# A change to a kernel

A Trainium2 kernel in Tile. Each change is traced through the code before it is run; then its result is given, and at the end why.

## The inputs

From the reference program:

~~~python
D_MODEL = 1024
BATCH = 1
SEQ = 512
DEPTH = 2
DEC_BATCH = 1
DEC_SEQ = 512
PAST_LEN = 128
HEAD_DIM = 64
ATTN_PATTERNS = ((128, 1), (512, 4), (2048, 16))
N_PATTERNS = len(ATTN_PATTERNS)
ATTN_HEADS_PER_GROUP = 4
N_ATTN_HEADS = N_PATTERNS * ATTN_HEADS_PER_GROUP
ATTN_WIDTH = N_ATTN_HEADS * HEAD_DIM
ATTN_OUT = ATTN_HEADS_PER_GROUP * HEAD_DIM
ALIBI_MAX_EXP = 8.0
HYENA_WIDTH = D_MODEL // 4
HYENA_BANDS = 16
HYENA_EMB = 2 * HYENA_BANDS + 1
HYENA_FFN = 64
HYENA_TARGET = 1e-2
HYENA_FAST_DECAY = 0.3
HYENA_SLOW_DECAY = 1.5
IN_PROJ_WIDTH = 3 * ATTN_WIDTH + 3 * HYENA_WIDTH
MIX_OUT_WIDTH = ATTN_OUT + HYENA_WIDTH
RWKV_HEAD = 64
RWKV_HEADS = D_MODEL // RWKV_HEAD
DECAY_LORA = max(32, int(round(1.8 * D_MODEL ** 0.5 / 32)) * 32)
AAA_LORA = max(32, int(round(1.8 * D_MODEL ** 0.5 / 32)) * 32)
GATE_LORA = max(32, int(round(0.6 * D_MODEL ** 0.8 / 32)) * 32)
D_FF = ((8 * D_MODEL) // 3 + 127) // 128 * 128
RMS_EPS = 1e-6
GN_EPS = 64e-5
~~~

The reference program's inputs, by name, type and shape:

~~~text
x_prompt: float32 [1, 512, 1024]
x_sample: float32 [1, 512, 1024]
c_prompt: float32 [1, 1024]
c_sample: float32 [1, 1024]
l0_ada_w: float32 [1024, 6144]
l0_ada_b: float32 [6144]
l0_norm1: float32 [1024]
l0_norm2: float32 [1024]
l0_w_in: float32 [1024, 3072]
l0_short_w: float32 [3, 768]
l0_short_b: float32 [768]
l0_filt_w1: float32 [33, 64]
l0_filt_b1: float32 [64]
l0_filt_w2: float32 [64, 64]
l0_filt_b2: float32 [64]
l0_filt_w3: float32 [64, 64]
l0_filt_b3: float32 [64]
l0_filt_w4: float32 [64, 512]
l0_filt_freq: float32 [64]
l0_filt_bias: float32 [256]
l0_w_out: float32 [512, 1024]
l0_ffn_up: float32 [1024, 5632]
l0_ffn_conv_w: float32 [3, 2816]
l0_ffn_conv_b: float32 [2816]
l0_ffn_down: float32 [2816, 1024]
l1_ada_w: float32 [1024, 6144]
l1_ada_b: float32 [6144]
l1_norm1: float32 [1024]
l1_norm2: float32 [1024]
l1_mu: float32 [6, 1024]
l1_w_r: float32 [1024, 1024]
l1_w_k: float32 [1024, 1024]
l1_w_v: float32 [1024, 1024]
l1_w_o: float32 [1024, 1024]
l1_w0: float32 [2, 1024]
l1_w1: float32 [2, 1024, 64]
l1_w2: float32 [2, 64, 1024]
l1_a0: float32 [2, 1024]
l1_a1: float32 [2, 1024, 64]
l1_a2: float32 [2, 64, 1024]
l1_g1: float32 [1024, 160]
l1_g2: float32 [160, 1024]
l1_k_k: float32 [1024]
l1_k_a: float32 [1024]
l1_r_k: float32 [16, 64]
l1_ln_w: float32 [1024]
l1_ln_b: float32 [1024]
l1_ffn_up: float32 [1024, 5632]
l1_ffn_conv_w: float32 [3, 2816]
l1_ffn_conv_b: float32 [2816]
l1_ffn_down: float32 [2816, 1024]
final_norm: float32 [1024]
~~~

## The kernel

This version passes the check below. Parts that the changes do not touch are left out, as marked.

~~~python
import itertools
import math
from contextlib import ExitStack
import concourse.bass as bass
import concourse.tile as tile
from concourse import mybir
F32 = mybir.dt.float32
F32R = mybir.dt.float32r
AF = mybir.ActivationFunctionType
ALU = mybir.AluOpType
AX = mybir.AxisListType
PSUM = bass.MemoryType.PSUM
DRAM = bass.MemoryType.DRAM
D = 1024
L = 512
NS = 2
T = NS * L
KC = D // 128
DFF = 2816
NF = DFF // 128
NIN = 24
LORA = 64
GL = 160
C = 32
GRAIN, BEHIND = 1, True
SPLIT, WAVE = 2, 8
PW = [25, 40, 463, 20, 380, 20, 1800, 95, 50, 25, 10, 240, 21, 10, 435]
NCH = L // C
NPAIR = NCH // 2
VEC = {}
def _vec_layout():
    at = 0
    for name, n in (("adab0", 48), ("adab1", 48), ("n1_0", 8), ("n2_0", 8), ("n1_1", 8), ("n2_1", 8), ("fin", 8),
                    ("sw", 18), ("sb", 6), ("fbias", 2), ("cw0", 66), ("cb0", 22), ("cw1", 66), ("cb1", 22),
                    ("mu", 48), ("w0", 16), ("a0", 16), ("kk", 8), ("ka", 8), ("rk", 8), ("lnw", 8), ("lnb", 8),
                    ("fb1", 1), ("fb2", 1), ("fb3", 1), ("freq", 1), ("fw", 8), ("rest", 1)):
        VEC[name] = at
        at += n
    return at
NV = _vec_layout()
class K:
    def __init__(self, tc, a, outs):
        self.tc, self.nc, self.a, self.o = tc, tc.nc, a, outs
        self.ctx = ExitStack()
        self.side = ["left", "right"]
        self.grain, self.behind, self.last = KC, False, None
    def pool(self, name, bufs=1, space=None, ctx=None, side=None):
        kw = {} if space is None else {"space": space}
        if side:
            kw["side"] = side
        return (ctx or self.ctx).enter_context(self.tc.tile_pool(name=name, bufs=bufs, **kw))
    def ps(self, name="ps"):
        pool = self.psm[self.cur] or self.psl or self.psd
        return pool.tile([128, 512], F32, tag="pd" if pool is self.psd else "ps", name=name)
    def v(self, name, i=0, n=1):
        return self.vecs[:, VEC[name] + i:VEC[name] + i + n]
    def after(self, ins, prev):
        self.tc.add_manual_dep(ins.ins, prev.ins.name, mybir.DependencyInfo(mybir.DependencyClass.NoSync,
                               mybir.DependencyReason.DATA), reason="psum group order")
    def mm(self, *a, **k):
        return self.nc.tensor.matmul(*a, **k)
    def tr(self, *a, **k):
        return self.nc.tensor.transpose(*a, **k)
    @staticmethod
    def weave(*gens):
        live = [[0.0, g] for g in gens]
        while live:
            e = min(live, key=lambda e: e[0])
            r = next(e[1], None)
            if r is None:
                live.remove(e)
            else:
                e[0] += r + 1e-3
                yield r
    def load_w(self, src, nk, m=128, rows=128):
        nc = self.nc
        pool = self.wq.get(self.cur, self.wp)
        n = nk * m
        raw = self.wp.tile([128, 1024], F32, tag="wraw", bufs=2, name="wraw")[:rows, :n]
        nc.scalar.dma_start(raw, src)
        hi, lo = [], []
        for o in range(0, n, 512):
            w = min(512, n - o)
            h = pool.tile([128, 512], F32R, tag="whi", bufs=3, name="whi")[:rows, :w]
            nc.scalar.copy(h, raw[:, o:o + w])
            for p in range(0, w, 512):
                w2 = min(512, w - p)
                l = pool.tile([128, 512], F32R, tag="wlo", bufs=3, name="wlo")[:rows, :w2]
                nc.gpsimd.tensor_tensor(l, raw[:, o + p:o + p + w2], h[:, p:p + w2].bitcast(F32), ALU.subtract)
                lo += [l[:, i:i + m] for i in range(0, w2, m)]
            hi += [h[:, i:i + m] for i in range(0, w, m)]
        return hi, lo
    def mm3(self, out, w, x, first, last):
        nc = self.nc
        self.mm(out, w[0], x[0], start=first, stop=False)
        self.mm(out, w[0], x[1], start=False, stop=False)
        self.last = self.mm(out, w[1], x[0], start=False, stop=last)
    def dense(self, src, nk, xs, evac, m=128, before=()):
        wh, wl = self.load_w(src, nk, m)
        ps = self.psd.tile([128, 512], F32, tag="pd", name="pd")
        for k in range(nk):
            self.mm3(ps[:m], (wh[k], wl[k]), xs(k), k == 0, k == nk - 1)
            if (k + 1) % self.grain == 0 and k + 1 < nk:
                yield self.grain * 648
        yield from before
        evac(ps[:m])
        yield (nk % self.grain or self.grain) * 648
    def split(self, pool, src, shape, tag, bufs, hi_act=True, lo_eng=None):
        nc = self.nc
        hi = pool.tile(shape, F32R, tag=tag + "h", bufs=bufs, name=tag + "h")
        lo = pool.tile(shape, F32R, tag=tag + "l", bufs=bufs, name=tag + "l")
        if hi_act:
            nc.scalar.copy(hi, src)
        else:
            nc.vector.tensor_copy(hi, src)
        (lo_eng or nc.vector).tensor_tensor(lo, src, hi.bitcast(F32), ALU.subtract)
        return hi, lo
    def setup(self):
# ... lines 119 to 121 left out
        self.psd = self.pool("psd", bufs=3, space=PSUM)
        self.dp = self.pool("dram", space=DRAM)
        cp = self.cp
        self.cT = cp.tile([128, KC, NS], F32, name="cT")
        nc.scalar.dma_start(self.cT, a["cT"])
        self.vecs = cp.tile([128, NV], F32, name="vecs")
        nc.scalar.dma_start(self.vecs, a["vecs"])
        self.ident = cp.tile([128, 128], F32, name="ident")
        nc.scalar.dma_start(self.ident, a["ident"])
        self.ones = cp.tile([128, 128], F32, name="ones")
        nc.vector.memset(self.ones, 1.0)
        self.mhalf = cp.tile([128, 8], F32, name="mhalf")
        nc.vector.memset(self.mhalf, -0.5)
        self.rc = [cp.tile([128, 4], F32, name=f"rc{s}") for s in range(NS)]
        self.c0 = ExitStack()
        self.sc = self.pool("sc", ctx=self.c0, side="right").tile([128, KC, 32], F32, name="sc")
        nc.vector.memset(self.sc, 0.0)
        self.stp = self.pool("st", ctx=self.c0, side="right")
        self.c1 = ExitStack()
        self.hf = self.pool("hf", ctx=self.c1, side="right")
        self.small = []
        for n, shape in (("feat", [33, 512]), ("filt_w1", [33, 64]), ("filt_w2", [64, 64]), ("filt_w3", [64, 64])):
            t = self.hf.tile(shape, F32, name=n)
            nc.scalar.dma_start(t, a[n])
            self.small.append(t)
        sg = cp.tile([128, KC, NS], F32, name="sg")
        nc.scalar.activation(sg, self.cT, AF.Sigmoid)
        nc.vector.tensor_tensor(self.sc[:, :, 0:NS], sg, self.cT, ALU.mult)
        self.ada = [cp.tile([128, 48, NS], F32, name=f"ada{l}") for l in range(2)]
        self.A, self.psm, self.psl, self.at, self.wq = {}, {}, None, {}, {}
        self.r = [cp.tile([128, L], F32, name=f"r{s}") for s in range(NS)]
        sd = lambda n, shape: self.dp.tile(shape, F32, name=n)
# ... lines 154 to 157 left out
    def xsrc(self, i, s):
        return self.a["xT"][:, :, s * L:s * L + L] if i == 0 else self.xd[i, s]
    def ada_params(self, l, order, side):
        nc = self.nc
        for g in order:
            with ExitStack() as ctx:
                ap = self.pool(f"ada{l}{g}", bufs=1, ctx=ctx, side=side)
                ps = self.ps()
                for k in range(KC):
                    w = ap.tile([128, 4, 512], F32, tag="adaw", bufs=3, name="adaw")
# ... lines 168 to 172 left out
                m = ap.tile([128, 512], F32, tag="adam", name="adam")
# ... lines 174 to 183 left out
    def mod_cols(self, l, which):
        nc = self.nc
        o = 24 * which
        if (l, which) not in self.A:
            A = self.cp.tile([128, KC, NS], F32, name=f"A{l}{which}")
            nv = self.v(f"n{which + 1}_{l}", 0, 8)
            for s in range(NS):
                nc.vector.scalar_tensor_tensor(A[:, :, s], self.ada[l][:, o + 8:o + 16, s], 1.0, nv, ALU.add, ALU.mult)
            self.A[l, which] = A
        return self.A[l, which], self.ada[l][:, o:o + 8]
    def load_x(self, pool, i, s):
        x = [pool.tile([128, L], F32, name=f"x{c}") for c in range(KC)]
        for c in range(KC):
            self.nc.sync.dma_start(x[c], self.xsrc(i, s)[:, c])
        return x
    def stat_add(self, s, c, x, sq):
        nc = self.nc
        if c == 0:
            nc.scalar.activation(self.r[s], x, AF.Square)
        else:
            t = sq()
            nc.scalar.activation(t, x, AF.Square)
            nc.vector.tensor_tensor(self.r[s], self.r[s], t, ALU.add)
    def stat_end(self, s):
        nc = self.nc
        yield 3000
        ps = self.psd.tile([128, 512], F32, tag="pd", name="pd")
# ... lines 211 to 218 left out
        ps = self.psd.tile([128, 512], F32, tag="pd", name="pd")
        self.mm(ps, self.ones, self.r[s], start=True, stop=True)
        nc.scalar.copy(self.r[s], ps)
        yield 4000
    def modnorm(self, l, which, s, x, tmp, pool=None, keep=None):
        nc = self.nc
        A, B = self.mod_cols(l, which)
        hs = {}
        for c in range(KC):
            t = tmp.tile([128, L], F32, tag="nt", bufs=2, name="nt")
            nc.vector.tensor_tensor(t, x[c], self.r[s], ALU.mult)
            h = t if keep is None else keep(c)
            nc.scalar.activation(h, t, AF.Identity, bias=B[:, c, s:s + 1], scale=A[:, c, s:s + 1])
            if keep is None:
                hs[c] = self.split(pool, t, [128, L], f"h{c}", 1, lo_eng=nc.gpsimd if c % 2 else None)
        return hs
    def residual(self, pool, src, dst, l, row, s, m, ps):
        nc = self.nc
        t = pool.tile([128, L], F32, tag="res", bufs=2, name="res")
        nc.sync.dma_start(t, src[:, m])
        nc.vector.scalar_tensor_tensor(t, ps, self.ada[l][:, row + m, s:s + 1], t, ALU.mult, ALU.add)
        nc.sync.dma_start(dst[:, m], t)
        self.stat_add(s, m, t, lambda: pool.tile([128, L], F32, tag="sq", name="sq"))
    def dwconv(self, t, ps, w, b):
        nc = self.nc
        nc.scalar.activation(t, ps, AF.Identity, bias=b, scale=w(1))
        nc.vector.scalar_tensor_tensor(t[:, 1:], ps[:, :L - 1], w(0), t[:, 1:], ALU.mult, ALU.add)
        nc.vector.scalar_tensor_tensor(t[:, :L - 1], ps[:, 1:], w(2), t[:, :L - 1], ALU.mult, ALU.add)
    def ffn(self, l, s, groups=(4, 4, 4, 4, 3, 3)):
        nc, a, side = self.nc, self.a, self.side[s]
        G0 = max(groups)
        with ExitStack() as ctx:
# ... lines 251 to 262 left out
            for G in groups:
                mids = []
                for j in range(j0, j0 + G):
                    act = tp.tile([128, L], F32, tag="fa", bufs=2, name="fa")
                    def evac_a(ps, j=j, act=act):
                        self.dwconv(act, ps, lambda i: self.v(f"cw{l}", i * NF + j), self.v(f"cb{l}", j))
                        nc.scalar.activation(act, act, AF.Gelu_apprx_tanh)
                    def evac_g(ps, j=j, act=act):
                        nc.vector.tensor_tensor(act, act, ps, ALU.mult)
                        mids.append(self.split(mp, act, [128, L], "mid", G0))
                    yield from self.dense(a[f"up{l}"][j], KC, xs, evac_a)
                    yield from self.dense(a[f"up{l}"][NF + j], KC, xs, evac_g)
                for m in range(KC):
                    def evac_d(ps, m=m):
                        nc.vector.scalar_tensor_tensor(x[m], ps, self.ada[l][:, 40 + m, s:s + 1], x[m], ALU.mult, ALU.add)
                        if j0 + G == NF:
                            if l == 0:
                                nc.sync.dma_start(self.xd[2, s][:, m], x[m])
                            self.stat_add(s, m, x[m], lambda: tp.tile([128, L], F32, tag="fa", bufs=2, name="sq"))
# ... lines 282 to 289 left out
    def perm(self, ap, g, b):
        if g == 0:
            return ap[:, b * 128:b * 128 + 128]
        return ap.rearrange("p (i r) -> p r i", r=4)[:, b]
    def unperm(self, ap, g):
        return ap if g == 0 else ap.rearrange("p (i r) -> p r i", r=4)
    def unperm_src(self, ap, g):
        return ap if g == 0 else ap.rearrange("p (r i) -> p r i", r=4)
    def hyena_filter(self):
        nc, a, tp = self.nc, self.a, self.hf
        dc = tp.tile([128, 4, 512], F32, name="dc")
        df = tp.tile([128, 4, 512], F32, name="df")
        w4 = tp.tile([64, 512], F32, name="w4")
        win = tp.tile([128, 4, 256], F32, name="win")
# ... lines 304 to 306 left out
        fb = tp.tile([64, 3], F32, name="fb")
# ... lines 308 to 312 left out
        c1 = 6.28125
        c2 = float(math.floor((two_pi - c1) * 2 ** 21) / 2 ** 21)
        c3 = two_pi - c1 - c2
        MAGIC = 12582912.0
        for i, w in enumerate((w1, w2, w3)):
            ps = self.ps()
            self.mm(ps[:64], w, h, start=True, stop=True)
            z = tp.tile([64, 512], F32, tag="fz", name="fz")
            nc.scalar.activation(z, ps[:64], AF.Identity, bias=fb[:, i:i + 1], scale=fq)
            n = tp.tile([64, 512], F32, tag="fn", name="fn")
# ... lines 323 to 327 left out
            h = tp.tile([64, 512], F32, tag="fh", name="fh")
# ... lines 329 to 331 left out
        P = tp.tile([128, 4, 256], F32, name="P")
        Q = tp.tile([128, 4, 256], F32, name="Q")
        hw = tp.tile([128, 4, 2, 256], F32, name="hw")
# ... lines 335 to 344 left out
        one = tp.tile([128, 128], F32, name="one")
        nc.vector.memset(one, 1.0)
        ps = self.ps()
# ... lines 348 to 350 left out
        rn = tp.tile([128, 256], F32, name="rn")
# ... lines 352 to 355 left out
        alt = tp.tile([128, 4, 128], F32, name="alt")
# ... lines 357 to 359 left out
        F = tp.tile([128, 10, 256], F32, name="F")
        for part, (tab, src) in enumerate(((dc, P), (df, Q))):
            for f in range(4):
# ... lines 363 to 367 left out
                if special:
                    for t in range(4):
                        self.mm(ps[:, :256], alt[:, t], P[:, t], start=False, stop=t == 3)
                nc.vector.scalar_tensor_tensor(F[:, part * 4 + f], ps[:, :256], self.v("fw", part * 4 + f), rn, ALU.mult, ALU.mult)
                yield 4 * 430
        nc.vector.tensor_copy(F[:, 8], F[:, 0])
# ... lines 374 to 377 left out
        yield 0
        self.c1.close()
    def attention(self, s, hs, ap, op, then, early):
        nc, a = self.nc, self.a
        xs = lambda k: hs[k]
        nd = op.tile([128, 3, 4, 2, 4], F32, name="nd")
        z = op.tile([128, 516], F32, name="places")
        nc.sync.dma_start(z, a["places"])
        nm, den = nd[:, :, :, 0], nd[:, :, :, 1]
        rel = ap.tile([128, 640], F32, name="rel")
        nc.sync.dma_start(rel, a["rel"])
        O, V, qk = {}, {}, {}
        def project(g, hp):
            if hp == 0:
                V[g] = ap.tile([128, 4, 256], F32, tag="V", bufs=2, name="V")
                pv = [self.psd.tile([128, 512], F32, tag="pd", name="pv") for _ in range(2)]
                for i in range(2):
                    wh, wl = self.load_w(a["wva"][g, :, i * 4:i * 4 + 4], 4, 256)
                    for k0 in (0, 2):
                        for b in range(4):
                            o = pv[b // 2][:, b % 2 * 256:b % 2 * 256 + 256]
                            for k in (k0, k0 + 1):
                                first, last = i + k + b % 2 == 0, i + k == 4
                                hh, hl = (self.perm(t, g, b) for t in hs[i * 4 + k])
                                self.mm(o, hh, wh[k], start=first, stop=False, skip_group_check=True)
                                self.mm(o, hl, wh[k], start=False, stop=False, skip_group_check=True)
                                self.mm(o, hh, wl[k], start=False, stop=last, skip_group_check=True)
                    yield 48 * 109
                for b in range(0, 4, 2):
                    nc.scalar.copy(V[g][:, b:b + 2], pv[b // 2].rearrange("p (b c) -> p b c", b=2))
            qk[g, hp] = []
            for i, m in enumerate((g * 2 + hp, 6 + g * 2 + hp)):
                t = ap.tile([128, L], F32, tag=f"qk{i}", bufs=2, name=f"qk{i}")
                qk[g, hp].append(t)
                yield from self.dense(a["win"][m], KC, xs, lambda ps: nc.scalar.activation(t, ps, AF.Copy, scale=0.125 if i == 0 else 1.0))
        parts = [(g, hp) for g in range(3) for hp in range(2)]
        yield from project(*parts[0])
# ... lines 415 to 420 left out
    def attend(self, ap, g, hp, qk, V, rel, nm, den, O, op):
# ... lines 422 to 424 left out
        for h in range(2):
# ... lines 426 to 430 left out
            if g == 0:
                for b in range(4):
# ... lines 433 to 436 left out
                    sb = ap.tile([128, 512], F32, tag="sb", bufs=3, name="sb")
# ... lines 438 to 443 left out
            else:
# ... lines 445 to 447 left out
                sb = ap.tile([128, 512], F32, tag="sb", bufs=3, name="sb")
# ... lines 449 to 455 left out
        t = op.tile([128, L], F32, tag=f"O{g}{hp}", name="O")
        nc.scalar.copy(self.unperm(t, g), self.unperm_src(ops, g))
        O[g, hp] = t
    def attend_blocks(self, ap, g, head, row, blocks, V, nm, den, ops, last):
        nc = self.nc
        for b, p, keys in blocks:
# ... lines 462 to 466 left out
            pt = ap.tile([128, 384], F32, tag="pt", bufs=2, name="pt")
# ... lines 468 to 478 left out
    def combine(self, s, ap, nd, z, O, out):
        nc = self.nc
        ps = self.ps()
# ... lines 482 to 488 left out
        t = [ap.tile([128, 4, 4], F32, name=f"cmb{i}") for i in range(2)]
        e, de = [ap.tile([128, 3, 4, 4], F32, name=f"cme{i}") for i in range(2)]
# ... lines 491 to 514 left out
    def hyena_in(self, s, hs, pool, tmp):
        nc = self.nc
        xs = lambda k: hs[k]
        x0 = [pool.tile([128, L], F32, name=f"hx{i}") for i in range(2)]
        z = [pool.tile([128, L], F32, name=f"hz{i}") for i in range(2)]
        for part, c in ((1, 0), (1, 1), (2, 0), (2, 1), (0, 0), (0, 1)):
            i = part * 2 + c
            def evac(ps):
                if part == 2:
                    t = tmp.tile([128, L], F32, tag="sb", bufs=3, name="hv")
                else:
                    t = (x0 if part == 0 else z)[c]
                self.dwconv(t, ps, lambda j: self.v("sw", j * 6 + i), self.v("sb", i))
                if part == 2:
                    nc.gpsimd.tensor_tensor(z[c], z[c], t, ALU.mult)
            yield from self.dense(self.a["win"][18 + i], KC, xs, evac)
        self.hy = x0, z
    def hyena_tables(self, tp):
        nc, a = self.nc, self.a
        dc = tp.tile([128, 4, 512], F32, name="dc")
        df = tp.tile([128, 4, 512], F32, name="df")
        di = tp.tile([128, 4, 512], F32, name="di")
        F = tp.tile([128, 10, 256], F32, name="F")
        for t, n in ((dc, a["dftc"]), (df, a["dftf"]), (F, self.specd), (di, a["dfti"])):
            nc.sync.dma_start(t, n)
        return dc, df, di, F
    def hyena_conv(self, s, x0, z, mixed, mixp, side, tables):
        nc, a = self.nc, self.a
        with ExitStack() as ctx:
# ... lines 544 to 546 left out
            zt = tp.tile([128, 4, 256], F32, name="zt")
# ... lines 548 to 553 left out
            YR = tp.tile([128, 4, 256], F32, name="YR")
            YS = tp.tile([128, 4, 256], F32, name="YS")
            for f in range(4):
# ... lines 557 to 561 left out
                FR, FS = F[:, f], F[:, 4 + f]
                FR0, FS0 = (F[:, 8], F[:, 9]) if f == 0 else (FR, FS)
                t1 = tp.tile([128, 2, 256], F32, tag="hy1", name="hy1")
# ... lines 565 to 571 left out
            for c in range(2):
# ... lines 573 to 578 left out
                t = tp.tile([128, L], F32, tag="hyo", name="hyo")
# ... lines 580 to 583 left out
    def stats0(self, s):
        tp = self.stp
        for c in range(KC):
            x = tp.tile([128, L], F32, tag="x", bufs=2, name="x")
            self.nc.sync.dma_start(x, self.xsrc(0, s)[:, c])
            self.stat_add(s, c, x, lambda: tp.tile([128, L], F32, tag="sq", bufs=2, name="sq"))
            yield 500
        yield from self.stat_end(s)
    def mixer0(self, s):
        nc, a, side = self.nc, self.a, self.side[s]
        with ExitStack() as ctx:
            c3 = ctx.enter_context(ExitStack())
            self.psm[s] = self.pool(f"psm0{s}", bufs=5, space=PSUM, ctx=c3, side=side)
            zp = self.pool(f"hz{s}", ctx=ctx, side=side)
            att = [zp.tile([128, L], F32, name=f"att{i}") for i in range(2)]
            tables, c4 = [], ctx.enter_context(ExitStack())
            with ExitStack() as c1:
                hp = self.pool(f"h{s}", ctx=c1, side=side)
                with ExitStack() as c2:
                    x = self.load_x(self.pool(f"x0{s}", ctx=c2, side=side), 0, s)
                    tmp = self.pool(f"nrm{s}", ctx=c2, side=side)
                    if s == 0:
                        for c in range(KC):
                            self.stat_add(s, c, x[c], lambda: tmp.tile([128, L], F32, tag="sq", bufs=2, name="sq"))
# ... lines 608 to 612 left out
                yield "ready"
                ap = self.pool(f"att{s}", ctx=c1, side=side)
                yield from self.attention(s, hs, ap, zp, self.hyena_in(s, hs, zp, ap), lambda: s == 0 and tables.append(self.hyena_tables(self.pool("hct", ctx=c4, side=self.side[1]))))
            yield "conv"
            x0, z = self.hy
            mixp = self.pool(f"mixed{s}", ctx=ctx, side=side)
            mixed = {}
            with ExitStack() as c1:
                cp = self.pool(f"cm{s}", ctx=c1, side=side)
                yield from self.weave(self.hyena_conv(s, x0, z, mixed, mixp, side, tables), self.combine(s, cp, *self.at_out, att))
                for c in range(2):
# ... lines 624 to 631 left out
    def mixer1(self, s):
        nc, a, side = self.nc, self.a, self.side[s]
        with ExitStack() as ctx:
# ... lines 635 to 637 left out
            with ExitStack() as c1:
                yield from self.rw_loop(s, c1)
            self.psl = None
            yield "out1"
            mp = self.pool(f"rwo{s}", ctx=ctx, side=side)
            tp = self.pool(f"rwt{s}", ctx=ctx, side=side)
            m = {}
            for c in range(KC):
                t = tp.tile([128, L], F32, tag="yl", bufs=2, name="yl")
# ... lines 647 to 652 left out
    def rw_project(self, s, ctx):
        nc, a, side = self.nc, self.a, self.side[s]
        sc = lambda key, c: self.rwd[key, s][c]
        mp = self.pool(f"xm{s}", ctx=ctx, side=side)
        hsel = mp.tile([128, 2, 32], F32, name="hsel")
        nc.sync.dma_start(hsel, a["hsel"])
        ka2 = mp.tile([128, KC], F32, name="ka2")
        nc.vector.tensor_scalar(ka2, self.v("ka", 0, KC), -2.0, 2.0, ALU.mult, ALU.add)
        rn = mp.tile([128, L], F32R, name="rn")
        o2 = self.pool(f"hid{s}", ctx=ctx, side=side)
        if s == 0:
            self.wq[0] = self.pool("wq", ctx=ctx, side=side)
            ctx.callback(lambda: self.wq.pop(0))
        c1 = ctx.enter_context(ExitStack())
        hp = self.pool(f"h1{s}", ctx=c1, side=side)
        o1 = self.pool(f"po{s}", ctx=c1, side=side)
        mu1 = hp.tile([128, 6 * KC], F32, name="mu1")
        nc.vector.tensor_scalar(mu1, self.v("mu", 0, 6 * KC), -1.0, 1.0, ALU.mult, ALU.add)
        mu2 = hp.tile([128, 6 * KC], F32, name="mu2")
        nc.vector.tensor_scalar(mu2, self.v("mu", 0, 6 * KC), 0.5, None, ALU.mult)
        h = [hp.tile([128, L + 2], F32, name=f"hp{c}") for c in range(KC)]
        A, B = self.mod_cols(1, 0)
        for c in range(KC):
# ... lines 676 to 679 left out
            nc.vector.tensor_tensor(t, t, self.r[s], ALU.mult)
            nc.scalar.activation(t, t, AF.Identity, bias=B[:, c, s:s + 1], scale=A[:, c, s:s + 1])
        yield "project"
        xx, xs = [], {}
        def neighbours(c, pool, tag, bufs):
            n = pool.tile([128, L], F32, tag=tag, bufs=bufs, name="xmn")
            nc.gpsimd.tensor_tensor(n, h[c][:, 0:L], h[c][:, 2:L + 2], ALU.add)
            return n
        def differences(pool):
            for c in range(KC):
                n = neighbours(c, pool, f"xx{c}", 1)
                nc.vector.scalar_tensor_tensor(n, n, 0.5, h[c][:, 1:L + 1], ALU.mult, ALU.subtract)
                xx.append(n)
                yield 1200
        def mix(i):
            for c in range(KC):
                j = i * KC + c
                t = o1.tile([128, L], F32, tag="xmf", bufs=2, name="xmf")
                if xx:
                    nc.vector.scalar_tensor_tensor(t, xx[c], self.v("mu", j), h[c][:, 1:L + 1], ALU.mult, ALU.add)
                else:
                    n = neighbours(c, o1, "t1", 2)
                    nc.scalar.activation(t, h[c][:, 1:L + 1], AF.Copy, scale=mu1[:, j:j + 1])
                    nc.vector.scalar_tensor_tensor(t, n, mu2[:, j:j + 1], t, ALU.mult, ALU.add)
                xs[c] = self.split(mp, t, [128, L], "xm", 8, lo_eng=nc.gpsimd if xx and c % 2 else None)
                yield 900
        def new(tag, bufs=2, pool=None):
            return (pool or o1).tile([128, L], F32, tag=tag, bufs=bufs, name=tag)
        def put(key, c, t):
            nc.sync.dma_start(sc(key, c), t)
        def get(key, c, tag, **kw):
            t = new(tag, **kw)
            nc.sync.dma_start(t, sc(key, c))
            return t
        if s == 0:
            yield from differences(self.pool(f"xx{s}", ctx=c1, side=side))
        pn = self.psd.tile([128, 512], F32, tag="pd", name="pn")
        yield from mix(2)
        yield "mixed"
        late = []
        def k_evac(ps, c):
            while late:
                late.pop()()
            t = new("t1")
            nc.scalar.copy(t, ps)
            put("k", c, t)
            sq = new("t1")
            nc.scalar.activation(sq, ps, AF.Square, scale=self.v("kk", c))
            q = slice(c // 2 * 32, c // 2 * 32 + 32)
            late.append(lambda: self.mm(pn[q], hsel[:, c % 2], sq, start=c % 2 == 0, stop=c % 2 == 1))
        def r_evac(ps, c):
            t = new("t1")
            nc.scalar.copy(t, ps)
            put("r", c, t)
        def wide(name, evac, before):
            now = dict(xs)
            for c in range(KC):
                yield from self.dense(a[name][c], KC, lambda k: now[k], lambda ps: evac(ps, c), before=before if c == KC - 1 else ())
        yield from wide("wk", k_evac, mix(0))
        late.pop()()
        t = new("t1")
        nc.scalar.activation(t, pn, AF.Sqrt)
        nc.vector.tensor_scalar(t, t, 1e-12, None, ALU.max)
        nc.vector.reciprocal(t, t)
        hi = o1.tile([128, L], F32R, tag="t1", bufs=2, name="rnh")
        nc.scalar.copy(hi, t)
        nc.vector.scalar_tensor_tensor(rn, hi.bitcast(F32), self.v("rest"), t, ALU.mult, ALU.add)
        yield from wide("wr", r_evac, mix(4))
        yield "half"
        hid = {}
        for n, key, nxt in (("a", "la1", 1), ("w", "lw1", 5), ("g", "lg1a", None), ("g", "lg1b", 3)):
            m = 32 if key == "lg1b" else 128
            def evac(ps):
                t = new("t1")[:m]
                nc.scalar.activation(t, ps, {"a": AF.Copy, "w": AF.Tanh, "g": AF.Sigmoid}[n])
                if key == "lg1a":
                    hid[key] = self.split(o2, t, [m, L], key, 1)
                    return
                for d in range(1 if n == "g" else 2):
                    st = o2.tile([128, L], F32R, name=f"{key}{d}")
# ... lines 760 to 772 left out
        blk = o1.tile([128, 128], F32, name="blkp")
        nc.sync.dma_start(blk, a["blk"])
        hselt = o1.tile([128, 2, 128], F32R, name="hselt")
# ... lines 776 to 778 left out
        self.psm[s] = None if s else self.pool(f"psp{s}", bufs=5, space=PSUM, ctx=ctx, side=side)
        def bonus(c, t, k):
            p2 = self.ps()
            self.mm(p2, blk, k, start=True, stop=True)
            nc.vector.tensor_tensor(k, t, p2, ALU.mult)
            put("bon", c, k)
        for c in range(KC):
# ... lines 786 to 816 left out
            ps = self.ps()
            self.mm3(ps, (wh[4], wl[4]), hid["lg1a"], True, False)
            nc.gpsimd.tensor_copy(wh[5][64:96], wl[5][64:96].bitcast(F32))
            self.last = self.mm(ps, wh[5][0:96], hid["lg1b", 0][0:96], start=False, stop=True)
            gt = new("po")
            nc.scalar.copy(gt, ps)
            put("g", c, gt)
            yield 4 * 216
            late.append((c, t, k))
            p2 = self.ps()
            for i in range(4):
                self.tr(p2[:, i * 128:i * 128 + 128], t[:, i * 128:i * 128 + 128], self.ident)
            p3 = p2.rearrange("p (g v) -> p g v", v=64)
            mean = o1.tile([128, 8], F32, tag="vm", bufs=2, name="vm")
# ... lines 831 to 836 left out
            yield 440
        bonus(*late.pop())
    def rw_loop(self, s, ctx):
        nc, a = self.nc, self.a
        P = lambda n, b=1: self.pool(f"{n}{s}", bufs=b, ctx=ctx, side=self.side[s])
        self.psl = self.psm[s] = self.pool(f"psl{s}", bufs=3, space=PSUM, ctx=ctx, side=self.side[s])
        px = self.pool(f"pxu{s}", bufs=1, space=PSUM, ctx=ctx, side=self.side[s])
        rc = P("rwc")
        self.rmask = rc.tile([128, 2, 2, 64], F32, name="rmask")
        nc.sync.dma_start(self.rmask, a["rmask"])
        self.smask = rc.tile([128, L], mybir.dt.bfloat16, name="smask")
        nc.vector.memset(self.smask, 1.0)
        nc.vector.memset(self.smask.rearrange("p (n t) -> p n t", t=C)[:, :, 0:1], 0.0)
        self.ka1 = rc.tile([128, KC], F32, name="ka1")
        nc.vector.tensor_scalar(self.ka1, self.v("ka", 0, KC), -1.0, 1.0, ALU.mult, ALU.add)
        self.pin, self.tmp, self.per = P("pin"), P("tmp"), P("per", 2)
        NW = KC + NCH // WAVE - 1
        self.X = px.tile([128, 2, 512], F32, name="X")
        nc.vector.memset(self.X, 0.0)
        self.G = rc.tile([128, NW * WAVE, 2, 2], F32, name="G")
        nc.gpsimd.memset(self.G, 0.0)
        self.Sg = self.per.tile([128, 2, 2, 64], F32, tag="Sg", bufs=1, name="Sg")
        nc.gpsimd.memset(self.Sg, 0.0)
        self.S = None
        pairs = [[dict(c=c, d=d, a=c % 2, r=1 - c % 2) for d in range(2)] for c in range(KC)]
        for p in pairs:
            for st in p:
                st["own"] = p[0]
        def prepare(c):
            if c >= KC:
                return [iter(())] * 3
            f = [self.rw_front(s, st) for st in pairs[c]]
            return f + [self.rw_back(s, pairs[c])]
        def step(g, n=1):
            for _ in range(n):
                next(g, 0)
        now = prepare(0)
        for g in now:
            for _ in g:
                yield 2000
        plan = {0: (0, 0), 1: (0,), 2: (0,), 3: (0, 1), 4: (0, 1), 5: (0, 1), 6: (0, 1), 7: (0, 1), 8: (0, 1), 9: (1, 3), 10: (1,), 11: (1, 3), 12: (1, 3), 13: (1,),
                **{n: (2,) for n in range(14, 23)}}
        now = prepare(1)
        step(now[0])
        post = iter(())
        for w in range(NW):
            live = [st for c in range(max(0, w - NCH // WAVE + 1), min(KC, w + 1)) for st in pairs[c]]
            for n, r in enumerate(self.rw_steps(w, live)):
                for g in plan.get(n, ()):
                    step((now + [post])[g])
                yield r
            for g in now + [post]:
                sum(g)
            now = prepare(w + 2)
            step(now[0])
            c = w - NCH // WAVE + 1
            post = self.rw_post(c, s, pairs[c][0]) if c >= 0 else iter(())
        sum(post)
        yield 0
    def rw_front(self, s, st):
# ... lines 897 to 899 left out
        tmp, pin, per = self.tmp, self.pin, self.per
        ch = lambda ap: ap.rearrange("p (n t) -> p n t", t=C)
        eo = lambda ap: ap.rearrange("p n (k e) -> p n k e", e=SPLIT)
        def spread(ap):
            v = ap.rearrange("p n (e k) -> p n k e", e=SPLIT)
            return v if d else v[:, :, ::-1, ::-1]
        tile1 = lambda tag, i, shape, bufs: per.tile(shape, F32, tag=f"{tag}{i}", bufs=bufs[i], name=tag)
        def load(key, tag):
            t = pin.tile([128, L], F32, tag=tag, name="ld_" + tag)
            nc.sync.dma_start(t, self.rwd[key, s][c])
            return t
# ... lines 911 to 917 left out
        E = tmp.tile([128, NCH, C + 1], F32, tag="E", name="E")
# ... lines 919 to 921 left out
        em = tmp.tile([128, L], F32, tag="em", name="em")
        nc.scalar.activation(em, cs, AF.Exp, scale=kap)
        yield 0
        nc.gpsimd.tensor_copy(self.gate_of(st, 0, NCH), E[:, ::-1, 0] if d else E[:, :, C])
        BK = tmp.tile([128, NCH, 2, C], F32, tag="big", bufs=2, name="BK")
# ... lines 927 to 931 left out
        AR = st["AR"] = [None] * 4
# ... lines 933 to 946 left out
        if d == 0:
            st["s1"] = self.dp.tile([64, C, C], F32, tag="inv1", bufs=2, name="inv1")
        s1 = own["s1"]
        ps = [self.ps() for _ in range(2)]
# ... lines 951 to 967 left out
        if d:
            U = own["U"] = tmp.tile([128, C, C], F32, tag="big", bufs=2, name="U")
            W = own["W"] = tmp.tile([128, C, C // SPLIT], F32, tag="W", name="W")
# ... lines 971 to 974 left out
        TBK = st["TBK"] = [None] * 4
# ... lines 976 to 985 left out
    def gate_of(self, st, m0, m1):
        t0 = WAVE * st["c"]
        return self.G[:, t0 + m0:t0 + m1, st["d"], st["c"] % 2]
    @staticmethod
    def place(ap, q, i):
        return ap[q * 64 + i * 32:q * 64 + i * 32 + 32]
    def rw_back(self, s, pair):
        nc = self.nc
        per, tmp = self.per, self.tmp
        c, ia, ir, U, W = (pair[0][n] for n in ("c", "a", "r", "U", "W"))
        s2 = self.dp.tile([64, C, C], F32, tag="inv2", bufs=2, name="inv2")
        K = C // SPLIT
        U4, W4 = (x.rearrange("p (e k) c -> p e k c", e=SPLIT) for x in (U, W))
        for j in range(C - 1):
            k, e = j // SPLIT, j % SPLIT
            shape = [128, SPLIT, K - k, k + 1]
            w = tmp.tile([128, 144], F32, tag="sub", name="sub")[:, :SPLIT * (K - k) * (k + 1)].rearrange("p (e k c) -> p e k c", e=SPLIT, k=K - k)
# ... lines 1003 to 1022 left out
        pair[0]["Y"] = per.tile([128, 4, 128], F32, tag="Y", bufs=3, name="Y")
        UV = pair[0]["UV"] = [per.tile([128, 2, 128], F32, tag=f"UV{i}", bufs=(3, 2, 2, 3)[i], name="UV") for i in range(4)]
# ... lines 1025 to 1028 left out
    def rw_steps(self, w, live):
        nc, per, X = self.nc, self.per, self.X
        H = [slice(h * 64, h * 64 + 64) for h in range(2)]
        UV = lambda st, j: st["own"]["UV"][j // 2][:, j % 2]
        gate = []
        begun = set()
        def mm(out, bank, rows, wt, x, stop):
            i = self.mm(out, wt, x, start=(bank, rows[0]) not in begun, stop=stop, skip_group_check=True)
            begun.update((bank, r) for r in rows)
            if self.behind and gate and self.last is not None:
                self.after(i, self.last)
            gate.clear()
        for i in range(WAVE):
            tau = w * WAVE + i
            begun.clear()
            gate.append(1)
            us = []
            for st in live:
                m = tau - WAVE * st["c"]
                d = st["d"]
                n = NCH - 1 - m if d else m
                us.append((st, m, d, st["c"] % 2, n, n // 2, n % 2))
            V0 = tau % 2 * 128
            sv = lambda g: slice(V0 + g * 64, V0 + g * 64 + 64)
            uu = lambda g: slice(256 + g * 64, 320 + g * 64)
            ss = lambda g: slice(384 + g * 64, 448 + g * 64)
            for st, m, d, g, n, j, q in us:
                for h in range(2):
                    if m:
                        mm(X[H[q], h, sv(g)], h, (2 * q, 2 * q + 1), st["AR"][m // 4][H[h], n % 4].rearrange("p b t -> p (b t)"), self.S[H[h], d, g], False)
            for h in range(2):
                for st, m, d, g, n, j, q in us:
                    vr = slice(q * 64 + st["r"] * 32, q * 64 + st["r"] * 32 + 32)
                    mm(self.place(X, q, st["a"])[:, h, sv(g)], h, (2 * q + st["a"],), st["Am"][m // 8][vr, h, j % 4, st["a"] * C:st["a"] * C + C], UV(st, j)[vr, H[h]], True)
            xs = per.tile([128, 2, 2, 64], F32, tag="xs", bufs=1, name="xs")
            nc.scalar.activation(xs, X[:, :, V0:V0 + 128].rearrange("p h (g v) -> p h g v", g=2), AF.Copy, scale=-1.0)
            yield PW[6] * (1 if w < KC else PW[8] / 100)
            gate.append(1)
            for h in range(2):
                for st, m, d, g, n, j, q in us:
                    ur = slice(q * 64 + st["a"] * 32, q * 64 + st["a"] * 32 + 32)
                    mm(X[ur, h, uu(g)], h, (2 * q + st["a"],), st["Am"][m // 8][ur, h, j % 4, st["a"] * C:st["a"] * C + C], xs[ur, h, g], True)
            for st, m, d, g, n, j, q in us:
                ur = slice(q * 64 + st["a"] * 32, q * 64 + st["a"] * 32 + 32)
                dst = UV(st, j)[ur].rearrange("p (h v) -> p h v", h=2)
                nc.scalar.copy(dst, X[ur, :, uu(g)])
            yield PW[6] * (1 if w < KC else PW[8] / 100)
            gate.append(1)
            for h in range(2):
                for st, m, d, g, n, j, q in us:
                    mm(self.place(X, q, st["r"])[:, h, sv(g)], h, (2 * q + st["r"],), st["Am"][m // 8][H[q], h, j % 4, st["r"] * C:st["r"] * C + C], UV(st, j)[H[q], H[h]], True)
            for st, m, d, g, n, j, q in us:
                for h in range(2):
                    if m < NCH - 1:
                        mm(X[H[h], d, ss(g)], d, (2 * h, 2 * h + 1), st["TBK"][m // 4][H[q], n % 4 // 2, H[h]], UV(st, j)[H[q], H[h]], True)
            S = self.S = per.tile([128, 2, 2, 64], F32, tag="S", bufs=1, name="S")
            nc.vector.tensor_tensor(S, X[:, :, 384:512].rearrange("p d (g v) -> p d g v", g=2), self.Sg, ALU.add)
            Sg = self.Sg = per.tile([128, 2, 2, 64], F32, tag="Sg", bufs=1, name="Sg")
            nc.gpsimd.tensor_tensor(Sg, S, self.G[:, tau, :, :, None].to_broadcast([128, 2, 2, 64]), ALU.mult)
            if i == WAVE - 1:
                nc.gpsimd.memset(Sg[:, :, (w + 1) % 2], 0.0)
            for st, m, d, g, n, j, q in us:
                dst = st["own"]["Y"][(n % 4) * 32:(n % 4) * 32 + 32, n // 4].rearrange("p (h v) -> p h v", h=2)
                src = self.place(X, q, st["r"])[:, :, sv(g)]
                if m >= NCH // 2:
                    nc.vector.tensor_tensor(dst, dst, src, ALU.add)
                else:
                    nc.scalar.copy(dst, src)
            yield PW[6] * (1 if w < KC else PW[8] / 100)
    def rw_post(self, c, s, st):
        nc, tmp = self.nc, self.tmp
        Y = st["Y"]
        def load(key):
            t = tmp.tile([128, L], F32, tag="g", name=key)
            nc.sync.dma_start(t, self.rwd[key, s][c])
            return t
        bon = load("bon")
        y8 = Y.rearrange("p i (h v) -> p (i h) v", h=2)
        sq = tmp.tile([128, 8, 64], F32, tag="em", name="psq")
        nc.scalar.activation(sq, y8, AF.Square)
        var = tmp.tile([128, 8], F32, tag="pvar", name="pvar")
        nc.vector.tensor_reduce(var, sq, AX.X, ALU.add)
        nc.vector.tensor_scalar(var, var, 1.0 / 64, 64e-5, ALU.mult, ALU.add)
        nc.gpsimd.tensor_tensor(var, var, self.mhalf, ALU.pow)
        nc.vector.tensor_tensor(sq, y8, var[:, :, None].to_broadcast([128, 8, 64]), ALU.mult)
        yield 0
        ps = self.ps()
# ... lines 1116 to 1118 left out
        nc.scalar.activation(y, ps, AF.Identity, bias=self.v("lnb", c), scale=self.v("lnw", c))
# ... lines 1120 to 1125 left out
    def thread(self, s):
        yield from self.mixer0(s)
        yield "ffn0"
        yield from self.ffn(0, s)
        yield "mixer1"
        yield from self.mixer1(s)
        yield "ffn1"
        yield from self.ffn(1, s)
        yield "end"
    def extra(self, *gens):
        for g in gens:
            yield from g
        yield "end"
    def run(self, *steps):
        live = [[g, stop, float(w), 0.0, *share] for g, stop, w, *share in steps if self.at.get(g[0]) != stop or stop is None]
# ... lines 1141 to 1181 left out
def _blocks(np, w, m):
    k, n = w.shape
    return np.ascontiguousarray(w.reshape(k // 128, 128, n // m, m).transpose(2, 1, 0, 3))
# ... lines 1185 to 1192 left out
    def put(name, arr, rows=128):
        arr = np.asarray(arr).reshape(-1, rows)
        vec[:rows, VEC[name]:VEC[name] + arr.shape[0]] = arr.T
# ... lines 1196 to 1242 left out
def constants(np):
    o = {}
    f = np.float32
    FAR = f(1e32)
# ... lines 1247 to 1302 left out
def build(tc, a, o):
    k = K(tc, a, o)
    k.program()
def kernel(**inputs):
# ... lines 1307 to 1311 left out
    a = {n: nc.dram_tensor("in_" + n, v.shape, mybir.dt.from_np(v.dtype), kind="ExternalInput").ap() for n, v in arrays.items()}
    o = {"yT": nc.dram_tensor("out_yT", (128, KC, T), F32, kind="ExternalOutput").ap()}
# ... lines 1314 to 1319 left out
~~~

## The check

Each version is built for the chip and then run in the instruction-level simulator with its race detector on. The run must end, and the outputs must be finite and agree with the reference within bounds. A version can fail by a data race, a semaphore race, a deadlock, NaN or inf, wrong values, a read of memory that it has not written, or a refusal by the build. The simulator fills memory that was never written with NaN and refuses most reads of bytes that still belong to an earlier tile. Tile gives a tile its slot at its first write; tiles of one tag take their slots in the order in which the code first writes them, while other ready work may be reordered; a deadlock over slots is found when the kernel is built.

## Change 1, to the kernel above

~~~diff
--- before.py
+++ after.py
@@ -119,7 +119,7 @@
         nc, a = self.nc, self.a
         self.cp = self.pool("const")
         self.wp = self.pool("w")
-        self.psd = self.pool("psd", bufs=3, space=PSUM)
+        self.psd = self.pool("psd", bufs=2, space=PSUM)
         self.dp = self.pool("dram", space=DRAM)
         cp = self.cp
         self.cT = cp.tile([128, KC, NS], F32, name="cT")
@@ -593,7 +593,7 @@
         nc, a, side = self.nc, self.a, self.side[s]
         with ExitStack() as ctx:
             c3 = ctx.enter_context(ExitStack())
-            self.psm[s] = self.pool(f"psm0{s}", bufs=5, space=PSUM, ctx=c3, side=side)
+            self.psm[s] = self.pool(f"psm0{s}", bufs=6, space=PSUM, ctx=c3, side=side)
             zp = self.pool(f"hz{s}", ctx=ctx, side=side)
             att = [zp.tile([128, L], F32, name=f"att{i}") for i in range(2)]
             tables, c4 = [], ctx.enter_context(ExitStack())
@@ -664,6 +664,7 @@
             self.wq[0] = self.pool("wq", ctx=ctx, side=side)
             ctx.callback(lambda: self.wq.pop(0))
         c1 = ctx.enter_context(ExitStack())
+        self.psm[s] = None if s else self.pool(f"psn{s}", bufs=3, space=PSUM, ctx=c1, side=side)
         hp = self.pool(f"h1{s}", ctx=c1, side=side)
         o1 = self.pool(f"po{s}", ctx=c1, side=side)
         mu1 = hp.tile([128, 6 * KC], F32, name="mu1")
@@ -713,7 +714,7 @@
             return t
         if s == 0:
             yield from differences(self.pool(f"xx{s}", ctx=c1, side=side))
-        pn = self.psd.tile([128, 512], F32, tag="pd", name="pn")
+        pn = rn.bitcast(F32)
         yield from mix(2)
         yield "mixed"
         late = []
@@ -726,7 +727,14 @@
             sq = new("t1")
             nc.scalar.activation(sq, ps, AF.Square, scale=self.v("kk", c))
             q = slice(c // 2 * 32, c // 2 * 32 + 32)
-            late.append(lambda: self.mm(pn[q], hsel[:, c % 2], sq, start=c % 2 == 0, stop=c % 2 == 1))
+            def norms():
+                p = self.ps()
+                self.mm(p[q], hsel[:, c % 2], sq, start=True, stop=True)
+                if c % 2 == 0:
+                    nc.scalar.copy(pn[q], p[q])
+                else:
+                    nc.vector.tensor_tensor(pn[q], pn[q], p[q], ALU.add)
+            late.append(norms)
         def r_evac(ps, c):
             t = new("t1")
             nc.scalar.copy(t, ps)
@@ -839,7 +847,7 @@
     def rw_loop(self, s, ctx):
         nc, a = self.nc, self.a
         P = lambda n, b=1: self.pool(f"{n}{s}", bufs=b, ctx=ctx, side=self.side[s])
-        self.psl = self.psm[s] = self.pool(f"psl{s}", bufs=3, space=PSUM, ctx=ctx, side=self.side[s])
+        self.psl = self.psm[s] = self.pool(f"psl{s}", bufs=2, space=PSUM, ctx=ctx, side=self.side[s])
         px = self.pool(f"pxu{s}", bufs=1, space=PSUM, ctx=ctx, side=self.side[s])
         rc = P("rwc")
         self.rmask = rc.tile([128, 2, 2, 64], F32, name="rmask")
@@ -851,8 +859,9 @@
         nc.vector.tensor_scalar(self.ka1, self.v("ka", 0, KC), -1.0, 1.0, ALU.mult, ALU.add)
         self.pin, self.tmp, self.per = P("pin"), P("tmp"), P("per", 2)
         NW = KC + NCH // WAVE - 1
-        self.X = px.tile([128, 2, 512], F32, name="X")
-        nc.vector.memset(self.X, 0.0)
+        self.X = [px.tile([128, 2, 512], F32, name=f"X{i}") for i in range(2)]
+        for x in self.X:
+            nc.vector.memset(x, 0.0)
         self.G = rc.tile([128, NW * WAVE, 2, 2], F32, name="G")
         nc.gpsimd.memset(self.G, 0.0)
         self.Sg = self.per.tile([128, 2, 2, 64], F32, tag="Sg", bufs=1, name="Sg")
@@ -1027,7 +1036,7 @@
                 nc.sync.dma_start(self.place(UV[i], u % 2, ir)[:, u // 2], self.rwd["v", s][c, u * 32:u * 32 + 32, i * 128:i * 128 + 128])
         yield 0
     def rw_steps(self, w, live):
-        nc, per, X = self.nc, self.per, self.X
+        nc, per = self.nc, self.per
         H = [slice(h * 64, h * 64 + 64) for h in range(2)]
         UV = lambda st, j: st["own"]["UV"][j // 2][:, j % 2]
         gate = []
@@ -1048,10 +1057,8 @@
                 d = st["d"]
                 n = NCH - 1 - m if d else m
                 us.append((st, m, d, st["c"] % 2, n, n // 2, n % 2))
-            V0 = tau % 2 * 128
-            sv = lambda g: slice(V0 + g * 64, V0 + g * 64 + 64)
-            uu = lambda g: slice(256 + g * 64, 320 + g * 64)
-            ss = lambda g: slice(384 + g * 64, 448 + g * 64)
+            X = self.X[tau % 2]
+            sv, uu, ss = (lambda g, o=o: slice(o + g * 64, o + g * 64 + 64) for o in (0, 128, 256))
             for st, m, d, g, n, j, q in us:
                 for h in range(2):
                     if m:
@@ -1061,7 +1068,7 @@
                     vr = slice(q * 64 + st["r"] * 32, q * 64 + st["r"] * 32 + 32)
                     mm(self.place(X, q, st["a"])[:, h, sv(g)], h, (2 * q + st["a"],), st["Am"][m // 8][vr, h, j % 4, st["a"] * C:st["a"] * C + C], UV(st, j)[vr, H[h]], True)
             xs = per.tile([128, 2, 2, 64], F32, tag="xs", bufs=1, name="xs")
-            nc.scalar.activation(xs, X[:, :, V0:V0 + 128].rearrange("p h (g v) -> p h g v", g=2), AF.Copy, scale=-1.0)
+            nc.scalar.activation(xs, X[:, :, 0:128].rearrange("p h (g v) -> p h g v", g=2), AF.Copy, scale=-1.0)
             yield PW[6] * (1 if w < KC else PW[8] / 100)
             gate.append(1)
             for h in range(2):
@@ -1082,7 +1089,7 @@
                     if m < NCH - 1:
                         mm(X[H[h], d, ss(g)], d, (2 * h, 2 * h + 1), st["TBK"][m // 4][H[q], n % 4 // 2, H[h]], UV(st, j)[H[q], H[h]], True)
             S = self.S = per.tile([128, 2, 2, 64], F32, tag="S", bufs=1, name="S")
-            nc.vector.tensor_tensor(S, X[:, :, 384:512].rearrange("p d (g v) -> p d g v", g=2), self.Sg, ALU.add)
+            nc.vector.tensor_tensor(S, X[:, :, 256:384].rearrange("p d (g v) -> p d g v", g=2), self.Sg, ALU.add)
             Sg = self.Sg = per.tile([128, 2, 2, 64], F32, tag="Sg", bufs=1, name="Sg")
             nc.gpsimd.tensor_tensor(Sg, S, self.G[:, tau, :, :, None].to_broadcast([128, 2, 2, 64]), ALU.mult)
             if i == WAVE - 1:
~~~

### Trace

1. Hunks in order.
   - `psd` falls from 3 PSUM banks to 2.
   - `psm0{s}` grows from 5 to 6.
   - `psn{s}` is a new 3-bank pool in `c1`, for s = 0 only. For s = 1 `psm[1]` becomes None at that point.
   - `pn` becomes `rn.bitcast(F32)`, an SBUF tile, in place of a `pd` bank.
   - `norms()` replaces the accumulating matmul pair with one matmul per `c`, then a copy or an add into `pn[q]`.
   - `psl` falls from 3 to 2.
   - `self.X` becomes two tiles of [128, 2, 512].
   - `rw_steps` takes `X = self.X[tau % 2]`, with `sv`, `uu`, `ss` at columns 0, 128 and 256. The `xs` read is 0:128 and the `S` read is 256:384.

2. Bank totals. The Trainium skill's PSUM page gives 8 banks of 2 KiB per partition. Mixer 0: 2 + 6 = 8. One `X` tile is 2·512·4 = 4096 bytes, so two banks. The loop holds `psd` 2 + `psl` 2 + 4 = 8, where it was 3 + 3 + 2 = 8. The late projection: `psp` 5 + `psd` 2 = 7. Early projection of thread 0: `psn` 3 + 2 = 5. Each phase fits by itself.

3. Can `psn0` coexist with `psm01` or with `psp0`? With `psm01` the total would be 2 + 6 + 3 = 11, and with `psp0` it would be 10. The lines that place thread 1 against thread 0 (`run`, `program`) are left out, and so are the lines between the hidden projections and `blk`. In the printed lines, `hp`, `o1` and `xx` live in `c1` while `mp`, `o2` and `psp` do not, a separation that fits `c1` ending before `psp` opens. In `thread`, `mixer1` starts after all of `ffn(0, 0)`. No printed line shows an overlap, so this place stays open and is not counted as a fault.

4. Who writes `pn` before `AF.Sqrt` reads it? For c = 0, q = 0:32: matmul into `p[q]`, then `nc.scalar.copy(pn[q], p[q])`. For c = 1, same q: `pn[q] + p[q]`. c = 2, 3 cover 32:64; c = 6, 7 cover 96:128. Each `late` entry runs at the head of the next `k_evac`, and the eighth by `late.pop()()` after `wide`. All 128 rows are copied once, then added once, before the `Sqrt`. `c`, `q` and `sq` are locals of one `k_evac` call, so deferring cannot change them.

5. Is the aliasing with `rn` safe? `Sqrt` reads `pn` into `t`; `scalar_tensor_tensor(rn, hi.bitcast(F32), ..., t)` then rewrites the whole of `rn` as F32R. It is the same tile, so Tile tracks the write after read, and no F32 partial sum survives into later uses of `rn`. ScalarE and VectorE may read fp32 in PSUM; the add has one PSUM and one SBUF input. The matmul is M = 32 at a 32-aligned start partition with `start=True`, so its quadrant's bits are cleared.

6. Can `norms` deadlock on slots? For s = 0 it takes from `psn`. For s = 1 it takes from `psl` if one is open, else `psd`. Take the tight case, `psd` with 2 slots: dense tile Y(c) is written, then `p`, then Y(c+1). While Y(c) holds its slot, `p` needs the other one. Y(c) cannot be released until `sq(c)` is written, and `sq(c)` shares tag `t1` (2 bufs) with `sq(c-1)`, which `p`'s matmul reads. Suppose, then, that `p` has to get the other slot. Its holder is an older tile, such as Y(c-1), the previous `p` or one of the other thread, whose inputs and evacuation do not depend on `p`. It drains, `p` runs, and Y(c) drains.

7. `pv` in `project` takes both `psd` slots at once. Both are first written within the i = 0 trip, with no yield between. If another thread's partial dense tile holds a slot, its weights were loaded before its first matmul, so its remaining matmuls need no newer slot; it finishes and `pv[1]` starts. Between i = 0 and 1, `load_w` needs `whi` slots, released by matmuls of `pv` that already have their banks. No cycle appears.

8. `psl` with 2. The front takes `ps = [self.ps() for _ in range(2)]`: exactly two. `rw_post` takes one. Thread 1's printed end takes `ps`, evacuates it into `gt`, then takes `p2`, and the bonus takes another. The hidden middle of that loop is not printed. The printed uses need at most two together.

9. Start flags under two `X` tiles. `begun.clear()` runs each tau, so every step restarts on its own tile. tau = 0, c = 0, a = 0, m = 0: d = 0 has n = 0, q = 0; d = 1 has n = 15, q = 1. The value pass starts quadrants 0 and 2 of both banks; `uu` continues on them; the `r` pass starts quadrants 1 and 3; `ss` uses rows (0,1), (2,3), all begun. Old bits cannot turn an overwrite into an addition. With m > 0 the first matmul covers both quadrants of a half, then `a` and `r` accumulate in `sv`.
   A later group with other `g` finds clear bits in its own columns.

10. Stale or unwritten columns? Both tiles are memset to 0. tau = 0 uses tile 0, tau = 1 tile 1. At tau = 1 (m = 1) `self.S` holds tile 0's `ss` plus `Sg`, computed at tau = 0. At m = 15 no `ss` is written, and `S` for that g reads tile 1's value from two steps back. It is finite, and `memset(Sg[:, :, (w + 1) % 2], 0.0)` clears that g at the wave's end; the next `c` has m = 0 and skips `S`. In the last wave the dead g only feeds itself, times a G of 0.

11. Bank use in flight: the reads of `S` and `Y` at tau are on tile tau % 2, while tau + 1 writes the other four-bank half. At tau + 2 Tile orders the PE writes after those reads. The top column is 384 of 512.

12. Weighing: no printed line yields a wrong value or an unordered access. The riskiest new access is the partial sum kept in `rn`, closed by the full rewrite after `Sqrt`. The open risk is bank space around `psn0`, a build refusal if the hidden schedule overlaps it with `psm01`; next is a slot cycle in the smaller pools. The forecast is a pass.

Verdict before the run: it passes the check (chance of passing: 66 in 100).

### Result

The version deadlocked.

~~~text
DeadlockException: Deadlock detected!
Tile wraw_3785 (needed by I-3786, InstDMACopy from kernel.py::80) is waiting for a slot of tag 'wraw' (without tag= or offset=, a tile's tag is its name) of pool 'w' (bufs=2); all of that tag's slots are held by wraw_3648, wraw_3733.
Tile pd_3619 (needed by I-3620, InstMatmult from kernel.py::61) is waiting for a slot of tag 'pd' (without tag= or offset=, a tile's tag is its name) of pool 'psd' (bufs=2); all of that tag's slots are held by pv_3548, pv_3549.
Tile whi_3654 (needed by I-3655, InstTensorCopy from kernel.py::85) is waiting for a slot of tag 'whi' (without tag= or offset=, a tile's tag is its name) of pool 'w' (bufs=3); all of that tag's slots are held by whi_3611, whi_3615, whi_3650.
If the tiles on a line above must be live at the same time, raise bufs= for their tag or give some of them another tag.
  line 1321, in kernel: with tile.TileContext(nc) as tc:
~~~

## Trying a fix

`pd_3619` finds both banks of `psd` held by `pv_3548` and `pv_3549`. By the numbers, a `dense` call was traced at the yield of trip i = 0 in `project`: it loaded `whi_3611` and `whi_3615`, then asked for its bank. A second `dense` call followed with `whi_3650` and needs `whi_3654`, the fourth tile of a three-slot tag; trip i = 1 needs `wraw_3785`. The dense weights leave only after matmuls into `pd_3619`, that bank only after both `pv` tiles are evacuated, and evacuation needs `wraw_3785`, which waits behind `whi_3654`. Both `wraw` slots are held by raw weights of later dense calls, `wraw_3648` and `wraw_3733`. `bufs=2` for `psd` set it off; three banks left one for the dense call. A repair must keep foreign weights from between the two `pv` trips: yielding after both does so and keeps the bank saving. No other printed place holds the whole `psd` pool across a yield.

~~~diff
--- before.py
+++ after.py
@@ -403,5 +403,5 @@
                                 self.mm(o, hl, wh[k], start=False, stop=False, skip_group_check=True)
                                 self.mm(o, hh, wl[k], start=False, stop=last, skip_group_check=True)
-                    yield 48 * 109
+                yield 96 * 109
                 for b in range(0, 4, 2):
                     nc.scalar.copy(V[g][:, b:b + 2], pv[b // 2].rearrange("p (b c) -> p b c", b=2))
~~~

All four `whi` tiles of a `pv` pair are now requested before any later dense weight. Older dense tiles already have their weights ahead in the queue and drain first, so `pv` finishes without a newer slot. The summed cost stays 96 * 109, though the interleaving shifts. Later risks remain hidden by this fault: `psl` with two slots in left-out lines, and the overlap of `psn0` with thread 1. A pass is somewhat likelier than not. Chance of passing: 66 in 100.

The patched version was refused by the build.

~~~text
DOES NOT COMPILE: [INTERNAL_ERROR] [NCC_INLA001] Unhandled exception with message: === BIR verification failed ===
Reason: Instruction output is consumed by FP32r matmult I-9689 but is not rounded to FP32r
Instruction: I-8358
Opcode: TensorCopy
Instruction Source: (TensorCopy: I-8358)Source Kernel "kernel:"File "kernel.py",line 734
Output index: 0
Argument AP:
Access Pattern: [[512,32],[1,512]]
Offset: 0
Memory Location: {rn_7975}@SB<0,45536>(128x2048)#Internal DebugInfo: <rn_7975||[128, 512]>
[cut]
~~~

### A second try, on top of the first

The slot deadlock is gone; the build refusal that it hid now shows. The output at offset 0 of `rn_7975` covers 32 rows of 512 columns by `TensorCopy` `I-8358` from line 734: `nc.scalar.copy(pn[q], p[q])` in `norms`, for the first quadrant. `pn = rn.bitcast(F32)` makes that an unrounded fp32 write into a tile that the FP32r matmul `I-9689` consumes, and the verifier refuses it although `rn` is wholly rewritten in F32R after the `Sqrt`. The alias line set this off. The partial sums need an F32 tile that no FP32r matmul reads; rounding them instead would cost precision. A `t1` tile supplies it without new SBUF or PSUM: `pn` keeps one of its two slots until `Sqrt`. The message is cut after its memory location.

~~~diff
--- before.py
+++ after.py
@@ -715,5 +715,5 @@
         if s == 0:
             yield from differences(self.pool(f"xx{s}", ctx=c1, side=side))
-        pn = rn.bitcast(F32)
+        pn = new("t1")
         yield from mix(2)
         yield "mixed"
~~~

`rn` is then written only by its F32R instruction. The new risk is the tag `t1`: with `pn` in one slot, `t`, `sq` and the neighbour tiles of `mix(0)` must take turns in the other. Each `sq` leaves by a matmul that waits for no later `t1` tile, and `t` and `rnh` fit once `pn` is read, so no cycle appears. Refusals in left-out lines stay possible; a pass is likely. Chance of passing: 77 in 100.

The patched version passed the check.

The pass confirms that the two edits together suffice; the merged yield had already ended the deadlock, and the patched version was not run on a chip. The first try wrote "only after both `pv` tiles are evacuated"; one evacuated tile frees a bank. Its "must" is also too strong: slots of their own for the weights of `project` would break the cycle too, though that was not run. The lines that schedule the generators are left out; that `wraw_3785` belongs to trip i = 1 rests on the tile numbers and on the merged yield having ended the deadlock. Given up are the interleaving point between the trips, the `rn` alias and one `t1` slot.

## Why change 1 failed

The deciding rule, from the check and the message, is that slots of a tag go out in the order of first writes and a cycle stops the build. Before the change a third `psd` bank stayed free for `dense` while `pv` held two.

The second refusal has its own rule, from the build: it refuses an unrounded write such as this `TensorCopy` into a tile that an FP32r matmul reads, even where a later instruction rewrites the tile.

On a chip. The build stops while the instructions are being ordered, so no program exists and nothing reaches a chip.

The trace in hindsight. Step 7 reached the right tiles and the right gap, but tested only a dense tile that already held a slot before `pv`. It left unchecked a `dense` traced after `yield 48 * 109`, which by `wh, wl = self.load_w(src, nk, m)` holds weights before it asks for a bank. So its statement that the `whi` slots are "released by matmuls of `pv` that already have their banks" is false: two of the three were held by weights of that `dense`.

Step 5 checked the order of accesses to `rn` and the values, and step 12 called the risk "closed by the full rewrite after `Sqrt`". Neither asked whether the build accepts an fp32 write into a tile made for FP32r matmuls.

Step 11 misnames sizes: one `X` tile is two banks, so the "other four-bank half" is two banks. Step 12 ranked bank space around `psn0` as the first open risk; the patched version leaves those pool sizes alone, and it builds.

To carry over. When a shared pool loses a buffer, check each user that holds its slots across a yield: if that user still needs slots of another tag which another generator fills before asking for the same pool, follow both waits for a cycle. When a tile is reused under another dtype, check every write into it against what the build asks of the tile's readers.
